# A change to a kernel

A Trainium2 kernel in raw Bass. Each change is traced through the code before it is run; then its result is given, and at the end why.

## The inputs

From the reference program:

~~~python
D_MODEL = 1024
BATCH = 1
SEQ = 256
DEPTH = 1
DEC_BATCH = 8
DEC_SEQ = 4
PAST_LEN = 2048
PAGE_SIZE = 128
D_MIX = D_MODEL
SSD_WIDTH = D_MIX // 2
SSD_HEAD_DIM = 64
SSD_HEADS = SSD_WIDTH // SSD_HEAD_DIM
SSD_GROUPS = 2
HEADS_PER_GROUP = SSD_HEADS // SSD_GROUPS
D_STATE = 128
CONV_W = 4
CONV_DIM = SSD_WIDTH + 2 * SSD_GROUPS * D_STATE
SSD_CHUNK = 128
MLP_WIDTH = D_MIX - SSD_WIDTH
MLP_HEADS = 8
MLP_HEAD_DIM = MLP_WIDTH // MLP_HEADS
MLP_CHUNK = 128
IN_DIM = SSD_WIDTH + CONV_DIM + SSD_HEADS + 2 * MLP_WIDTH
N_EXPERTS = 32
TOP_K = 4
D_FF = D_MODEL
SWIGLU_LIMIT = 7.0
SWIGLU_ALPHA = 1.702
MOE_BLOCK = 128
PLE_DIM = 256
EPS = 1e-6
kernel_name = "hymba_ssd_chunkmlp_moe_step"
~~~

The reference program's inputs, by name, type and shape:

~~~text
x_prompt: float32 [1, 256, 1024]
x_sample: float32 [8, 4, 1024]
state_ssm: float32 [1, 8, 8, 64, 128]
state_conv: float32 [1, 8, 3, 1024]
p_prompt: float32 [1, 1, 256, 256]
p_sample: float32 [1, 8, 4, 256]
norm_mix_g: float32 [1, 1024]
w_in: float32 [1, 1024, 2568]
conv_w: float32 [1, 4, 1024]
conv_b: float32 [1, 1024]
dt_bias: float32 [1, 8]
a_log: float32 [1, 8]
d_skip: float32 [1, 8]
ssd_norm_g: float32 [1, 512]
v_norm_g: float32 [1, 512]
v_norm_b: float32 [1, 512]
w_spatial: float32 [1, 8, 128, 128]
b_spatial: float32 [1, 8, 128]
mlp_out_g: float32 [1, 512]
w_out: float32 [1, 1024, 1024]
norm_moe_g: float32 [1, 1024]
w_router: float32 [1, 1024, 32]
b_router: float32 [1, 32]
w_up: float32 [1, 32, 1024, 2048]
b_up: float32 [1, 32, 2048]
w_down: float32 [1, 32, 1024, 1024]
b_down: float32 [1, 32, 1024]
norm_ple_g: float32 [1, 1024]
w_ple_gate: float32 [1, 1024, 1024]
w_ple_proj: float32 [1, 256, 1024]
norm_final_g: float32 [1024]
~~~

## The kernel

This version passes the check below. Parts that the changes do not touch are left out, as marked.

~~~python
from contextlib import ExitStack
import concourse.bass as bass
from concourse import mybir
ALU = mybir.AluOpType
ACT = mybir.ActivationFunctionType
AX_X = mybir.AxisListType.X
F32 = mybir.dt.float32
BF16 = mybir.dt.bfloat16
I32 = mybir.dt.int32
P = 128
D = 1024
KD = D // P
T_PROMPT, B_S, L_S = 256, 8, 4
T_S = B_S * L_S
T = T_PROMPT + T_S
ROWS = [128, 128, T_S]
TOK = [slice(0, 128), slice(128, 256), slice(256, T)]
NCH = 3
ORDER = (2, 0, 1)
SSD, HEADS, HD, GROUPS, HPG, N_ST = 512, 8, 64, 2, 4, 128
CONV = 1024
MLP, MHEADS, MHD = 512, 8, 64
NE, TOPK, FF = 32, 4, 1024
PLE = 256
CAP = 64
PASSES = -(-T // CAP)
NCOL = PASSES * NE + 2
LIMIT, ALPHA, EPS = 7.0, 1.702, 1e-6
NEG = -1e30
BIG = 3e38
def plan_psum():
    both = [(c, hf) for c in range(NCH) for hf in range(2)]
    jobs = [("par", 2, None)]
# ... lines 34 to 50 left out
    few, more = (7, 6, 5), (5, 6, 7, 0, 1, 2)
# ... lines 52 to 54 left out
    turned = lambda c: [(("mT", c, 0), 1, more), (("mT", c, 1), 1, more)]
    jobs += turned(2) + [(("lg", 2), 1, more)]
    jobs += turned(0) + [(("pT", k), 1, more) for k in range(2)] + [(("lg", 0), 1, more), (("pp", 2), 2, more)]
    jobs += turned(1) + [(("pp", 0, 0), 1, more), (("lg", 1), 1, more), (("pp", 0, 1), 1, more), ("pos", 4, more)]
    jobs += [(("pp", 1, 0), 1, 3), (("pp", 1, 1), 1, 4), ("end_moe", 0, None)]
    jobs += [(("nT", c, hf), 1, b + hf) for c, b in ((2, 0), (0, 3), (1, 5)) for hf in range(2)]
    jobs += [(("pg", 2), 2, 7)] + [(("pg", c, hf), 1, 3 * c + hf) for c in range(2) for hf in range(2)]
    place, full, free, turn = {}, [0] * 8, [0] * 8, {}
    for name, reads, bank in jobs:
# ... lines 64 to 74 left out
def build(nc, I, O):
    PS = plan_psum()
    ctx = ExitStack()
    with ctx:
        def sb(name, shape, dt=F32):
            return ctx.enter_context(nc.sbuf_tensor(name, shape, dt))
        def semaphores(text):
            return {n: ctx.enter_context(nc.semaphore(n)) for n in text.split()}
# ... lines 83 to 86 left out
        ident, upper, strict, ones, negm = (sb(n, [P, P]) for n in ("ident", "upper", "strict", "ones", "negm"))
        upper_s, block_s, negm_s = (sb(n, [T_S, T_S]) for n in ("upper_s", "block_s", "negm_s"))
        seq_s = sb("seq_s", [T_S, B_S])
        rep4 = sb("rep4", [L_S, T_S])
        iota = sb("iota", [P, CAP])
        bias_ones = sb("bias_ones", [P, CAP], BF16)
        thr = sb("thr", [1, PASSES - 1])
        pf = sb("pf", [P, KD, 9])
        gmoe = sb("gmoe", [P, KD])
# ... lines 96 to 115 left out
        def view(at, *dims):
            n = 1
            for x in dims:
                n *= x
            v = arena[:, at:at + n]
            names = "abcd"[:len(dims)]
            return v.rearrange("p (%s) -> p %s" % (" ".join(names), " ".join(names)),
                               **dict(zip(names, dims))) if len(dims) > 1 else v
# ... lines 124 to 149 left out
        bsn = view(11008, P)
        lmat = [view(3840, HEADS, P), view(15872, HEADS, P)]
        lmat_s = view(19200, HEADS, T_S)[0:T_S]
        mbf = view(0, 4608).bitcast(BF16).rearrange("p (c t n) -> p c t n", c=NCH, t=3)
        mn = view(4608, NCH, D)
        sg, sl, sq = view(4608, 512), view(5120, 512), view(5632, 512)
        act_h = view(6144, 512)
# ... lines 157 to 161 left out
        sel = aT_flat[:, 2048:2240].bitcast(BF16).rearrange("p (x c s) -> p x c s", x=2, c=NCH)
        pos_t, gate_t = view(15872, NCH, NCOL), view(16358, NCH, NCOL)
        lgt, mrep, msk, gat, ex, prk = (view(16844 + 120 * n, NCH, 40) for n in range(6))
# ... lines 165 to 167 left out
        pp = view(17916, NCH, D)
        w_pp = ring[:, 20480:22528].rearrange("p (k n) -> p k n", k=2)
        prows = ring[:, 22528:23296].rearrange("p (c n) -> p c n", c=NCH)
        pT = ring[:, 23296:23872].rearrange("p (k t) -> p k t", k=2)
        part_rows = [slice(T_S * n, T_S * n + 3) for n in range(4)]
        up_rows3, down_rows3 = [part_rows[n] for n in (1, 2, 3, 1)], [part_rows[n] for n in (2, 2, 3, 3)]
        b_up3 = [(h if x < 3 else pp)[up_rows3[x], 2, :].bitcast(BF16) for x in range(4)]
        b_down3 = [pp[down_rows3[x], 2, 512 * (x % 2):512 * (x % 2) + 512].bitcast(BF16) for x in range(4)]
        pgs = view(10240, NCH, D)
        hn = view(4608, NCH, D)
        gfin = view(7680, D)
# ... lines 179 to 185 left out
        N_TILES, UP_TILES, N_BUFS, BODY, MID = 6, 4, 8, 4, 4
        def buf(x, j):
            return (N_TILES * x + j) % N_BUFS
        def nth(q, x, j):
            return (BODY * N_TILES // N_BUFS) * q + (N_TILES * x + j) // N_BUFS + 1
        def tile_of(x, j):
            r = buf(x, j)
            return ring[:, 4096 * r:4096 * (r + 1)] if r < N_TILES else view(7680 + 4096 * (r - N_TILES), 4096)
        def up_cols(x, j, a, hf, n):
            cols = tile_of(x, j)[:, 2048 * a + 1024 * hf:2048 * a + 1024 * hf + 1024]
            return cols.rearrange("p (q m w) -> p q m w", m=2, w=4)[:, :, n, :]
        bank = [ctx.enter_context(nc.psum_tensor(f"bank{b}", [P, 512], F32)) for b in range(8)]
        bup_split = nc.dram_tensor("bup_split", [3, NE, 2 * FF + D], BF16, kind="Internal").ap()
        bank_full = [ctx.enter_context(nc.semaphore(f"bank_full{b}")) for b in range(8)]
        bank_free = [ctx.enter_context(nc.semaphore(f"bank_free{b}")) for b in range(8)]
        S = semaphores(
            "a_ok ach act_ready aex_ok anexp a0_free a0_full a1_free a1_full bmask_ok brow_in bs_in bup_in "
            "bup_parts bup_stored cmask_ok consts conv_ok cv_out dec_in dt dt_in dtabs dtadd dtexp dtln "
            "eac_ok end_moe fin_ss fss g_ok g_ready gex gf_in gl_ok h0_in h0t_used hf_out hfin hss ident_ok "
            "lexp m1_ok m2_ok m3_ok m_ok mask_ok mbf_zero mix_done mix_ok mn_ok moe_done mss ngm_ok npass_ok "
            "ns_out pads par_in pb_in pch pg_sig pg_sum pr_in r1_ok rs_p_ok sel_ok sig_ready sumsq tables "
            "u_in up_free up_full v_in v_out vch vgb_in vinit vn_ok w_used wmask wo_half wo_in wrt_in wsp_in "
            "gm_in xact_ok xdtd_ok xn_ok xt_full xt_ready y_full y_ok y_out ygs yn_ok yo_ok ysb_ok z_in")
        xbc_in = [ctx.enter_context(nc.semaphore(f"xbc_in{q}")) for q in range(4)]
        x_in = [ctx.enter_context(nc.semaphore(f"x_in{c}")) for c in range(NCH)]
        bias_in = [ctx.enter_context(nc.semaphore(f"bias_in{x}")) for x in range(BODY)]
        pw_in = [ctx.enter_context(nc.semaphore(f"pw_in{q}")) for q in range(2)]
        w_full = [ctx.enter_context(nc.semaphore(f"w_full{s}")) for s in range(N_BUFS)]
        s_full = [ctx.enter_context(nc.semaphore(f"s_full{s}")) for s in range(2)]
        s_free = [ctx.enter_context(nc.semaphore(f"s_free{s}")) for s in range(2)]
        SCATTER = [(2, None), (0, 0), (0, 1), (1, 0), (1, 1)]
        S_JOBS = [3, 2]
        S_READS = [4, 2]
        S_BASE = 8
        def filled(eng, name):
            b, full, _, _ = PS[name]
            eng.wait_ge(bank_full[b], full)
            return bank[b]
        def stored(eng, name):
            b, _, _, after = PS[name]
            eng.wait_ge(bank_free[b], after)
        def scatter_reads(j):
            return sum(2 if SCATTER[m][0] == 2 else 1 for m in range(j % 2, j + 1, 2))
        def experts_done(eng, n_pass, c):
            for j, (cj, _) in enumerate(SCATTER):
                if cj == c:
                    left = S_READS[j % 2] - scatter_reads(j)
                    eng.wait_ge(s_free[j % 2], n_pass * (NE // 2 * S_READS[j % 2]) - left + S_BASE)
        def freed(name):
            return bank_free[PS[name][0]]
        BANK_END = PS["end_moe"]
        N_CONST = 10
        CH = [(c, hf) for c in range(NCH) for hf in range(2)]
        hs3 = lambda ap: ap.rearrange("p (h d) -> p h d", d=HD)
        def over(ap, shape):
            return ap.unsqueeze(2).to_broadcast(shape)
        block = ctx.enter_context(nc.Block())
        @block.sync
        def _(sp):
# ... lines 245 to 275 left out
            def up_rows(ap, j):
                return ap[256 * j:256 * j + 256, :].rearrange("(p a) n -> p (a n)", a=2)
            def down_rows(ap, j):
                return ap[512 * j:512 * j + 512, :].rearrange("(p b) n -> p (b n)", b=4)
            def fetch_tile(e, x, j):
                w = I["w_up"][0] if j < UP_TILES else I["w_down"][0]
                w = w[e] if isinstance(e, int) else w[bass.ds(e, 1)].rearrange("e r n -> (e r) n")
                src = up_rows(w, j) if j < UP_TILES else down_rows(w, j - UP_TILES)
                sp.dma_start(tile_of(x, j), src).then_inc(w_full[buf(x, j)], 16)
            def fetch_bias(e, x):
                parts = bup_split[:, bass.ds(e, 1), :].rearrange("t a n -> (t a) n")
                sp.dma_start(b_up3[x], parts[:, 0:2 * FF]).then_inc(bias_in[x], 16)
                sp.dma_start(b_down3[x], parts[:, 2 * FF:]).then_inc(bias_in[x], 16)
            for j, job in ((2, "zuv2"), (4, ("v", 1)), (3, ("u", 1))):
                b, full, _, _ = PS[job]
                sp.wait_ge(bank_full[b], full)
# ... lines 292 to 300 left out
            sp.wait_ge(bank_full[b], full)
            fetch_tile(0, 0, 1)
            sp.wait_ge(S["mix_done"], 1)
            fetch_bias(0, 0)
            fetch_bias(1, 1)
            b, full, _, _ = PS[("pp", 1, 1)]
            sp.wait_ge(bank_full[b], full)
            fetch_tile(0, 0, 5)
            def fetch(i, e, x, js=range(N_TILES)):
                for j in js:
                    before, k = (i - 2, j + 4) if j < 2 else (i - 1, j - 2)
                    if k < 3:
                        sp.wait_ge(S["w_used"], 4 * before + k + 1)
                    elif k == 3:
                        sp.wait_ge(S["up_full"], 2 * before + 2)
                    elif k == 4:
                        sp.wait_ge(S["w_used"], 4 * before + 4)
                    else:
                        sp.wait_ge(S["y_full"], before + 2)
                    if j == 0:
                        fetch_bias(e, x)
                    fetch_tile(e, x, j)
            fetch(1, 1, 1, range(2, N_TILES))
            for x in range(2, BODY):
                fetch(x, x, x)
            with sp.Fori(1, NE // BODY) as q:
                for x in range(BODY):
                    fetch(BODY * q + x, BODY * q + x, x)
            sp.wait_ge(S["npass_ok"], 1)
            n_pass = sp.value_load(npi[0:1, 0:1], min_val=1, max_val=PASSES)
            with sp.If(n_pass > 1):
# ... lines 332 to 353 left out
        def _(pool):
            n_done = [0]
            def step(ins):
                n_done[0] += 1
                ins.then_inc(S["pch"], 1)
                pool.wait_ge(S["pch"], n_done[0])
# ... lines 360 to 380 left out
            step(pool.affine_select(out=upper_s[:, :], in_=block_s[:, :], compare_op=ALU.is_ge, fill=0.0,
                                    base=0, pattern=[[1, T_S]], channel_multiplier=-1))
            pool.tensor_scalar(negm_s[:, :], upper_s[:, :], -1.0, -NEG, ALU.add, ALU.mult).then_inc(S["consts"], 1)
            step(pool.affine_select(out=seq_s[:, :], in_=ones[0:T_S, 0:B_S], compare_op=ALU.is_ge, fill=0.0, base=0,
                                    pattern=[[-L_S, B_S]], channel_multiplier=1))
            pool.affine_select(out=seq_s[:, :], in_=seq_s[:, :], compare_op=ALU.is_ge, fill=0.0, base=L_S - 1,
                               pattern=[[L_S, B_S]], channel_multiplier=-1).then_inc(S["consts"], 1)
            step(pool.memset(rep4[:, :], 0.0))
            r4 = rep4[:, :].rearrange("p (b s) -> p b s", b=B_S)
            pool.affine_select(out=r4, in_=r4, compare_op=ALU.not_equal, fill=1.0, base=0,
                               pattern=[[0, B_S], [1, L_S]], channel_multiplier=-1).then_inc(S["consts"], 1)
            pool.iota(iota[:, :], pattern=[[1, CAP]], base=0, channel_multiplier=0,
                      allow_small_or_imprecise_dtypes=True).then_inc(S["consts"], 1)
            pool.memset(bias_ones[:, :], 1.0).then_inc(S["consts"], 1)
            pool.iota(thr[:, :], pattern=[[CAP, PASSES - 1]], base=CAP, channel_multiplier=0,
                      allow_small_or_imprecise_dtypes=True).then_inc(S["consts"], 1)
            one_m = ones[:, 0:T_S].unsqueeze(1).to_broadcast([P, B_S, T_S])
            step(pool.affine_select(out=seqm, in_=one_m, compare_op=ALU.is_ge, fill=0.0, base=0,
                                    pattern=[[-L_S, B_S], [1, T_S]], channel_multiplier=0))
            pool.affine_select(out=seqm, in_=seqm, compare_op=ALU.is_ge, fill=0.0, base=L_S - 1,
                               pattern=[[L_S, B_S], [-1, T_S]], channel_multiplier=0).then_inc(S["consts"], 1)
            pool.wait_ge(S["wsp_in"], 16)
            pool.affine_select(out=wsp, in_=wsp, compare_op=ALU.is_ge, fill=0.0, base=0,
                               pattern=[[0, MHEADS], [-1, P]], channel_multiplier=1).then_inc(S["wmask"], 1)
            pool.wait_ge(S["bup_in"], 32)
            step(pool.tensor_copy(bup_p[:, 0, :], bup_f))
            step(pool.tensor_tensor(bup_r, bup_f, bup_p[:, 0, :], ALU.subtract))
# ... lines 408 to 437 left out
                .then_inc(S["pr_in"], 16)
            pool.dma_start(prows[0:T_S, 2, :], I["p_sample"][0].rearrange("b s d -> (b s) d")).then_inc(S["pr_in"], 16)
            pool.wait_ge(S["mix_done"], 1)
            pool.memset(mbf[:, 2, :, :], 0.0).then_inc(S["mbf_zero"], 1)
            pool.memset(lgt, BIG).then_inc(S["tables"], 1)
            for table, value in ((top4, BIG), (gat, 0.0), (prk, 0.0), (pos_t, -1.0), (gate_t, 0.0)):
                pool.memset(table, value).then_inc(S["tables"], 1)
# ... lines 445 to 449 left out
        def _(pe):
            def open_bank(name):
                b, _, before, _ = PS[name]
                if before:
                    pe.wait_ge(bank_free[b], before)
                return bank[b]
            def close_bank(name, mm):
                mm.then_inc(bank_full[PS[name][0]], 1)
# ... lines 458 to 463 left out
            def transposed(name, src, c, k0=0):
                o = open_bank(name)
                for j in range(4):
                    k = k0 + j
                    mm = pe.transpose(o[:, j * ROWS[c]:(j + 1) * ROWS[c]], src[0:ROWS[c], c, k * P:(k + 1) * P],
                                      ident[0:ROWS[c], 0:ROWS[c]])
                close_bank(name, mm)
# ... lines 471 to 560 left out
            def project_step(tag, n, c, k):
                if k == 0:
                    pe.wait_ge(S[tag + "_in"], 16)
                    open_bank((tag, c))
                mm = pe.matmul(bank[PS[(tag, c)][0]][:, :], aT[:, k, TOK[c]], w_zuv[n][:, k, :],
                               start=(k == 0), stop=(k == KD - 1))
                if k == KD - 1:
                    close_bank((tag, c), mm)
            def project(tag, n, c):
                for k in range(KD):
                    project_step(tag, n, c, k)
# ... lines 572 to 603 left out
            def y_diag(c):
                stored(pe, ("cb", c))
                o = open_bank(("yd", c))
                for hh in range(HEADS):
                    lt = lmat[c][:, hh, :] if c < 2 else lmat_s[:, hh, :]
                    mm = pe.matmul(o[0:ROWS[c], hh * HD:(hh + 1) * HD], lt, xdt[0:ROWS[c], c, hh * HD:(hh + 1) * HD],
                                   start=True, stop=True)
                close_bank(("yd", c), mm)
# ... lines 612 to 625 left out
            def h0_rows(b):
                o = open_bank(("h0T", b))
                for t in range(4):
                    mm = pe.transpose(o[:, t * P:(t + 1) * P], h0[:, b, t, :], ident[:, :])
                close_bank(("h0T", b), mm)
# ... lines 631 to 677 left out
            def out_product(c):
                stored(pe, ("cat", c, 1))
                rows_product("wo", c, w_o, range(4, 8), first=False, split=True)
            def turn_rows(n, c):
                pe.wait_ge(S["mn_ok"], n + 1)
                transposed(("mT", c, 0), mn, c)
                transposed(("mT", c, 1), mn, c, 4)
            def logits(c):
                stored(pe, ("mT", c, 0))
                stored(pe, ("mT", c, 1))
                o = open_bank(("lg", c))
                for k in range(KD):
                    mm = pe.matmul(o[0:ROWS[c], 0:NE], aT[:, k, TOK[c]], wrt[:, k, :],
                                   start=(k == 0), stop=(k == KD - 1))
                close_bank(("lg", c), mm)
# ... lines 693 to 727 left out
            pe.wait_ge(bank_free[2], BANK_END[1][2])
            def gather(x):
                for d in range(KD):
                    for c in range(NCH):
                        for t in range(3):
                            mm = pe.matmul(bank[2][:, CAP * d:CAP * d + CAP], mbf[:, c, t, 2 * P * (d // 2) + d % 2:2 * P * (d // 2 + 1):2],
                                           sel[:, x, c, :], start=(c == 0 and t == 0), stop=(c == 2 and t == 2))
                mm.then_inc(S["xt_full"], 1)
            pe.wait_ge(S["m3_ok"], 3)
            pe.wait_ge(S["sel_ok"], 1)
            gather(0)
# ... lines 739 to 741 left out
            for sem in s_full:
                pe.sem_inc(sem, S_BASE)
            def scatter(m, jobs):
                for j in jobs:
                    c, hf = SCATTER[j]
                    before = scatter_reads(j - 2) if j >= 2 else 0
                    pe.wait_ge(s_free[j % 2], S_READS[j % 2] * m + before + S_BASE)
                    o = bank[5 + j % 2]
                    for f in ((hf,) if c < 2 else (0, 1)):
                        mm = pe.matmul(o[:, :] if c < 2 else o[T_S * f:T_S * f + T_S, :], gselT[:, TOK[c]],
                                       ysb[:, 512 * f:512 * f + 512], start=True, stop=True)
                    mm.then_inc(s_full[j % 2], 1)
            def expert(q, x, add_before):
                i, m, odd = BODY * q + x, 2 * q + x // 2, x % 2
                pe.wait_ge(S["up_free"], 2 * i + 1)
                pe.wait_ge(bias_in[x], 32 * q + 32)
                for n in range(2):
                    for hf in range(2):
                        pe.matmul(bank[n][CAP * hf:CAP * hf + CAP, :], bias_ones[up_rows3[x], :],
                                  b_up3[x][:, 1024 * hf:1024 * hf + 1024]
                                  .rearrange("p (q m w) -> p q m w", m=2, w=4)[:, :, n, :], start=True, stop=False)
                pe.wait_ge(S["xt_ready"], i + 1)
                for j in range(UP_TILES):
# ... lines 765 to 786 left out
                for n in range(2):
                    if n == 0:
                        pe.wait_ge(S["a0_free"], i + 1)
                    else:
                        pe.wait_ge(S["a1_free"], 3 * m + 2 * odd + 1)
                    pe.wait_ge(S["act_ready"], 2 * i + 2 + n)
                    for b in range(2):
                        mm = pe.transpose(bank[7 if n else 3][:, b * P:(b + 1) * P],
                                          act_h[:, 256 * n + b:256 * n + 256:2], ident[:, :])
                    mm.then_inc(S["a1_full"] if n else S["a0_full"], 1)
                pe.wait_ge(S["ysb_ok"], 2 * i + 1)
                for hf in range(2):
                    pe.matmul(bank[4][CAP * hf:CAP * hf + CAP, :], bias_ones[down_rows3[x], :],
                              b_down3[x][:, 512 * hf:512 * hf + 512], start=True, stop=False)
                pe.wait_ge(S["a0_free"], i + 2)
                for k in range(8):
                    t, b = divmod(k, 4)
                    if b == 0:
                        pe.wait_ge(w_full[buf(x, UP_TILES + t)], 16 * nth(q, x, UP_TILES + t))
                    if k == 2:
                        pe.wait_ge(S["a1_free"], 3 * m + 2 * odd + 2)
                    for hf in range(2):
                        mm = pe.matmul(bank[4][CAP * hf:CAP * hf + CAP, :], actT[:, b, t, :],
# ... lines 810 to 812 left out
                        mm.then_inc(S["y_full"], 1)
                    elif k == 3:
                        mm.then_inc(S["w_used"], 1)
            for x in range(BODY):
                expert(0, x, x == 2)
            with pe.Fori(1, MID) as q:
                for x in range(BODY):
                    expert(q, x, x % 2 == 0)
            pe.wait_ge(S["npass_ok"], 1)
            n_pass = pe.value_load(npi[0:1, 0:1], min_val=1, max_val=PASSES)
            with pe.Fori(MID, n_pass * (NE // BODY)) as q:
# ... lines 824 to 826 left out
            scatter(n_pass * (NE // 2) - 1, range(5))
            pe.wait_ge(S["moe_done"], 1)
            for c in ORDER:
                transposed(("nT", c, 0), h, c)
# ... lines 831 to 842 left out
        def _(act):
            n_done = [0]
            def step(ins):
                n_done[0] += 1
                ins.then_inc(S["ach"], 1)
                act.wait_ge(S["ach"], n_done[0])
# ... lines 849 to 859 left out
            def squares(scratch, src, sums, sem, n):
                if n:
                    act.wait_ge(S[sem], n)
                act.activation(scratch, src, ACT.Square, accum_out=sums).then_inc(S[sem], 1)
# ... lines 864 to 873 left out
            def store_xbc(t):
                o = filled(act, ("xbc", t))
                act.activation(xp[:, t, 3:T_PROMPT + 3], o[:, 0:T_PROMPT], ACT.Copy).then_inc(freed(("xbc", t)), 1)
                act.activation(xps[:, t, 3:, :], o[:, T_PROMPT:T].rearrange("p (b s) -> p s b", b=B_S), ACT.Copy)\
                   .then_inc(freed(("xbc", t)), 1)
# ... lines 879 to 927 left out
            def gelu(name, c, dst):
                o = filled(act, (name, c))
                act.activation(dst[:, c, :], o[:, :], ACT.Gelu_apprx_tanh).then_inc(freed((name, c)), 1)
# ... lines 931 to 948 left out
            for n, c in enumerate(ORDER):
                r = slice(0, ROWS[c])
                act.wait_ge(S["mix_ok"], n + 1)
                squares(junk[r, :], us[r, c, :], ss_m[r, c:c + 1], "mss", n)
            jh = pp[:, 0, :]
            def row_squares(n):
                c = ORDER[n]
                r = slice(0, ROWS[c])
                for job in ([("wo", 2)] if c == 2 else [("wo", c, 0), ("wo", c, 1)]):
                    stored(act, job)
                squares(jh[r, :], h[r, c, :], ss_o[r, c:c + 1], "hss", n)
            def part(n, k):
                c = ORDER[n]
                r = slice(0, ROWS[c])
                src, before, done = ((mn, "mn_ok", "m1_ok"), (mn, "r1_ok", "m2_ok"))[k]
                act.wait_ge(S[before], n + 1)
                act.activation(mbf[r, c, k, :], src[r, c, :], ACT.Copy).then_inc(S[done], 1)
            def gate_exp(n):
                c = ORDER[n]
                r = slice(0, ROWS[c])
                act.wait_ge(S["ngm_ok"], n + 1)
                act.activation(ex[r, c, 0:NE], lgt[r, c, 0:NE], ACT.Exp, bias=top4[r, c, 7:8]).then_inc(S["gex"], 1)
            def evacuate(tag, c, dst, f, scale=1.0):
                r = slice(0, ROWS[c])
                for hf in range(2):
                    o = filled(act, (tag, 2) if c == 2 else (tag, c, hf))
                    at = T_S * hf if c == 2 else 0
                    job = (tag, 2) if c == 2 else (tag, c, hf)
                    act.activation(dst[r, c, 512 * hf:512 * hf + 512], o[at:at + ROWS[c], :], f, scale=scale)\
                       .then_inc(freed(job), 1)
            row_squares(0)
            act.wait_ge(S["mbf_zero"], 1)
            part(0, 0)
            row_squares(1)
            part(1, 0)
            part(0, 1)
            row_squares(2)
            for k in range(2):
                o = filled(act, ("pT", k))
                act.activation(pT[:, k, :], o[:, 0:T], ACT.Copy).then_inc(freed(("pT", k)), 1)
            part(2, 0)
            evacuate("pp", 2, pp, ACT.Copy)
# ... lines 991 to 997 left out
            for sem in (S["a0_free"], S["a1_free"], S["ysb_ok"]):
                act.sem_inc(sem, 1)
            def expert(q, x):
                i, m, odd = BODY * q + x, 2 * q + x // 2, x % 2
                act.wait_ge(S["act_ready"], 2 * i + 1)
                for n in range(2):
                    act.wait_ge(S["g_ready"], 2 * i + 1 + n)
                    act.activation(sq[:, 256 * n:256 * n + 256], sg[:, 256 * n:256 * n + 256], ACT.Sigmoid,
                                   scale=ALPHA).then_inc(S["sig_ready"], 1)
                if odd:
                    act.wait_ge(S["a1_full"], 3 * m + 2)
                    act.activation(gselT, bank[7][:, 0:T], ACT.Copy).then_inc(S["a1_free"], 1)
                act.wait_ge(S["y_full"], i + 1)
                act.wait_ge(S["a0_full"], i + 1)
                act.activation(actT[:, 0:2, :, :].rearrange("p f a s -> p (f a s)"), bank[3][:, 0:2 * P], ACT.Copy)\
                   .then_inc(S["a0_free"], 1)
                act.wait_ge(S["a1_full"], 3 * m + 2 * odd + 1)
                act.activation(actT[:, 2:4, :, :].rearrange("p f a s -> p (f a s)"), bank[7][:, 0:2 * P], ACT.Copy)\
                   .then_inc(S["a1_free"], 1)
                act.wait_ge(S["y_full"], i + 2)
                act.activation(ysb[CAP * odd:CAP * odd + CAP, 0:512], bank[4][0:CAP, :], ACT.Copy)\
                   .then_inc(S["ysb_ok"], 1)
# ... lines 1020 to 1052 left out
        def _(dve):
            n_done = [0]
            def put(ins):
                n_done[0] += 1
                ins.then_inc(S["vch"], 1)
                return n_done[0]
            def after(n):
                dve.wait_ge(S["vch"], n)
            def step(ins):
                after(put(ins))
# ... lines 1063 to 1097 left out
            def turned(tag, g, order):
                for c, hf in order:
                    o = filled(dve, (tag, c, hf))
                    n = ROWS[c]
                    tt(aT[:, 4 * hf:4 * hf + 4, TOK[c]], o[:, 0:4 * n].rearrange("p (k t) -> p k t", k=4),
                       over(pf[:, 4 * hf:4 * hf + 4, g], [P, 4, n]), ALU.mult).then_inc(freed((tag, c, hf)), 1)
# ... lines 1104 to 1107 left out
                def tap(n, j):
                    return xp[:, t, j:j + T_PROMPT] if n == 0 else xps[:, t, j:j + L_S, :]
# ... lines 1110 to 1144 left out
            dve.tensor_copy(hs3(aex[0:T_S, :]), over(av[0:T_S, 2, :], [T_S, HEADS, HD])).then_inc(S["aex_ok"], 1)
# ... lines 1146 to 1210 left out
            def add_diagonal(c):
                r = slice(0, ROWS[c])
                o = filled(dve, ("yd", c))
                tt(xs[r, c, :], xs[r, c, :], o[r, :], ALU.add).then_inc(freed(("yd", c)), 1)
                stored(dve, ("yd", c))
# ... lines 1216 to 1265 left out
            def new_states(ts):
                for t in ts:
                    for bh in range(2):
                        o = filled(dve, ("ns", t, bh))
                        for j in range(4):
                            b = 4 * bh + j
                            stt(h0[:, b, t, :], h0[:, b, t, :], decs[:, t, b:b + 1], o[:, j * P:(j + 1) * P],
                                ALU.mult, ALU.add).then_inc(freed(("ns", t, bh)), 1)
# ... lines 1274 to 1303 left out
            def residual(n):
                c = ORDER[n]
                r = slice(0, ROWS[c])
                for m in range(2 if c == 2 else 1):
                    for hf in range(2):
                        job = ("wo", 2) if c == 2 else ("wo", c, hf)
                        at = T_S * (2 * m + hf) if c == 2 else 0
                        o = filled(dve, job)
                        if m:
                            dve.wait_ge(freed(job), PS[job][2] + 1 + hf)
                        part = h[r, c, 512 * hf:512 * hf + 512]
                        tt(part, part, o[at:at + ROWS[c], :], ALU.add).then_inc(freed(job), 1)
            def normalise(n):
                c = ORDER[n]
                r = slice(0, ROWS[c])
                dve.wait_ge(S["hss"], n + 1)
                rstd(rs_o[:, c:c + 1], ss_o[:, c:c + 1], D)
                ts(mn[r, c, :], h[r, c, :], rs_o[r, c:c + 1], None, ALU.mult).then_inc(S["mn_ok"], 1)
            def rest(n, k):
                c = ORDER[n]
                r = slice(0, ROWS[c])
                if k == 1:
                    dve.wait_ge(S["m1_ok"], n + 1)
                    tt(mn[r, c, :], mn[r, c, :], mbf[r, c, 0, :], ALU.subtract).then_inc(S["r1_ok"], 1)
                else:
                    dve.wait_ge(S["m2_ok"], n + 1)
                    tt(mbf[r, c, 2, :], mn[r, c, :], mbf[r, c, 1, :], ALU.subtract).then_inc(S["m3_ok"], 1)
            def choose(n):
                c = ORDER[n]
                r = slice(0, ROWS[c])
                o = filled(dve, ("lg", c))
                tt(lgt[r, c, 0:NE], o[r, 0:NE], brow[r, :], ALU.add).then_inc(freed(("lg", c)), 1)
                stored(dve, ("lg", c))
                step(dve.max(top8[r, c, :], lgt[r, c, 0:NE]))
                step(dve.tensor_copy(top4[r, c, 0:4], top8[r, c, 0:4]))
                step(dve.match_replace(mrep[r, c, :], top4[r, c, :], lgt[r, c, :], -BIG))
                tt(msk[r, c, 0:NE], mrep[r, c, 0:NE], lgt[r, c, 0:NE], ALU.not_equal).then_inc(S["mask_ok"], 1)
                ts(top4[r, c, 7:8], top8[r, c, 0:1], -1.0, None, ALU.mult).then_inc(S["ngm_ok"], 1)
            dve.wait_ge(S["v_out"], 16)
            dve.wait_ge(S["hf_out"], 16)
# ... lines 1344 to 1362 left out
            rest(2, 2)
            dve.wait_ge(S["mask_ok"], 3)
            o = filled(dve, "pos")
            for c in range(NCH):
                r = slice(0, ROWS[c])
                stt(prk[r, c, 0:NE], o[r, NE * c:NE * c + NE], 1.0, msk[r, c, 0:NE], ALU.add, ALU.mult)\
                    .then_inc(freed("pos"), 1)
            dve.tensor_reduce(npf[0:1, 0:1], o[0:1, 3 * NE:4 * NE], AX_X, ALU.max).then_inc(freed("pos"), 1)
            stored(dve, "pos")
            def places(p):
                return put(ts(pos_t[:, :, NE * p:NE * p + NE], prk[:, :, 0:NE], float(-1 - CAP * p), None, ALU.add))
            def pick(x, i):
                at = pos_t[:, :, bass.ds(i, 1)].to_broadcast([P, NCH, CAP])
                tt(sel[:, x, :, :], iota[:, :].unsqueeze(1).to_broadcast([P, NCH, CAP]), at, ALU.is_equal)\
                    .then_inc(S["sel_ok"], 1)
# ... lines 1378 to 1381 left out
            step(ts(npf[0:1, 6:7], npf[0:1, 5:6], 1.0, None, ALU.add))
            dve.tensor_copy(npi[:, :], npf[0:1, 6:7]).then_inc(S["npass_ok"], 1)
            for n, c in enumerate(ORDER):
                r = slice(0, ROWS[c])
# ... lines 1386 to 1395 left out
            def gathered(x, n):
                dve.wait_ge(S["xt_full"], n)
                tt(xT[:, x, :, :], bank[2][:, :].rearrange("p (k s) -> p k s", k=KD), over(gmoe[:, :], [P, KD, CAP]),
                   ALU.mult).then_inc(S["xt_ready"], 1)
            dve.wait_ge(S["gm_in"], 16)
            gathered(0, 1)
            dve.wait_ge(S["tables"], 7)
            for sem in (S["up_free"], S["act_ready"]):
# ... lines 1404 to 1406 left out
            def add_pair(m):
                for j, (c, hf) in enumerate(SCATTER):
                    r = slice(0, ROWS[c])
                    dve.wait_ge(s_full[j % 2], S_JOBS[j % 2] * m + j // 2 + 1 + S_BASE)
                    for n, f in enumerate((hf,) if c < 2 else (0, 1)):
                        part = h[r, c, 512 * f:512 * f + 512]
                        at = T_S * f if c == 2 else 0
                        before = scatter_reads(j - 2) if j >= 2 else 0
                        dve.wait_ge(s_free[j % 2], S_READS[j % 2] * m + before + n + S_BASE)
                        tt(part, part, bank[5 + j % 2][at:at + ROWS[c], :], ALU.add).then_inc(s_free[j % 2], 1)
            def expert(q, x, add_before):
                i, m, odd = BODY * q + x, 2 * q + x // 2, x % 2
                pick(1 - odd, i + 1)
                dve.wait_ge(S["sel_ok"], i + 1)
                tt(gsel[:, :, CAP * odd:CAP * odd + CAP], sel[:, odd, :, :],
                   gate_t[:, :, bass.ds(i, 1)].to_broadcast([P, NCH, CAP]), ALU.mult).then_inc(S["g_ok"], 1)
                if add_before:
                    add_pair(m - 1)
                for n in range(2):
                    dve.wait_ge(S["up_full"], 2 * i + 1 + n)
                    cols = bank[n][:, :].rearrange("p (f two) -> p f two", two=2)
                    half = slice(256 * n, 256 * n + 256)
                    ts(sg[:, half], cols[:, :, 0], LIMIT, None, ALU.min).then_inc(S["g_ready"], 1)
                    ts(sl[:, half], cols[:, :, 1], LIMIT, -LIMIT, ALU.min, ALU.max).then_inc(S["up_free"], 1)
                    dve.wait_ge(S["up_free"], 2 * i + 2 + n)
                    stt(sl[:, half], sl[:, half], 1.0, sg[:, half], ALU.add, ALU.mult).then_inc(S["gl_ok"], 1)
                    dve.wait_ge(S["gl_ok"], 2 * i + 1 + n)
                    dve.wait_ge(S["sig_ready"], 2 * i + 1 + n)
                    tt(act_h[:, half], sl[:, half], sq[:, half], ALU.mult).then_inc(S["act_ready"], 1)
                gathered(1 - odd, i + 2)
                dve.wait_ge(S["y_full"], i + 2)
                dve.tensor_copy(ysb[CAP * odd:CAP * odd + CAP, 512:1024], bank[4][CAP:2 * CAP, :]).then_inc(S["ysb_ok"], 1)
# ... lines 1439 to 1458 left out
            def gated(n):
                c = ORDER[n]
                r = slice(0, ROWS[c])
                for hf in range(2):
                    half = slice(512 * hf, 512 * hf + 512)
                    if c == 2:
                        dve.wait_ge(S["pg_sig"], hf + 1)
                    else:
                        stored(dve, ("pg", c, hf))
                    step(tt(pgs[r, c, half], pgs[r, c, half], pp[r, c, half], ALU.mult))
                    tt(h[r, c, half], h[r, c, half], pgs[r, c, half], ALU.add).then_inc(S["hfin"], 1)
            def final(n):
                c = ORDER[n]
                r = slice(0, ROWS[c])
                dve.wait_ge(S["fin_ss"], 2 * n + 2)
                step(tt(ss_f[:, c:c + 1], ss_f[:, c:c + 1], ss_f2[:, c:c + 1], ALU.add))
                rstd(rs_f[:, c:c + 1], ss_f[:, c:c + 1], D)
                for hf in range(2):
                    half = slice(512 * hf, 512 * hf + 512)
                    stt(yout[r, c, half], h[r, c, half], rs_f[r, c:c + 1], gfin[r, half], ALU.mult, ALU.mult)\
                        .then_inc(S["yo_ok"], 1)
# ... lines 1480 to 1495 left out
_INS = ["x_prompt", "x_sample", "state_ssm", "state_conv", "p_prompt", "p_sample", "norm_mix_g", "w_in", "conv_w",
# ... lines 1497 to 1499 left out
_OUTS = [("y_prompt", (1, T_PROMPT, D)), ("y_sample", (B_S, L_S, D)),
# ... lines 1501 to 1503 left out
def kernel(**inputs):
# ... lines 1505 to 1509 left out
    for name in _INS:
        a = _np.ascontiguousarray(inputs[name])
        arrays[f"in_{name}_dram"] = a
        ins[name] = nc.dram_tensor(f"in_{name}_dram", a.shape, mybir.dt.from_np(a.dtype), kind="ExternalInput").ap()
    for name, shape in _OUTS:
        outs[name] = nc.dram_tensor(f"out_{name}_dram", shape, F32, kind="ExternalOutput").ap()
# ... lines 1516 to 1519 left out
~~~

## The check

Each version is built for the chip and then run in the instruction-level simulator with its race detector on. The run must end, and the outputs must be finite and agree with the reference within bounds. A version can fail by a data race, a semaphore race, a deadlock, NaN or inf, wrong values, a read of memory that it has not written, or a refusal by the build. The simulator fills memory that was never written with NaN and refuses most reads of bytes that still belong to an earlier tile.

## Change 1, to the kernel above

~~~diff
--- before.py
+++ after.py
@@ -55,7 +55,7 @@
     turned = lambda c: [(("mT", c, 0), 1, more), (("mT", c, 1), 1, more)]
     jobs += turned(2) + [(("lg", 2), 1, more)]
     jobs += turned(0) + [(("pT", k), 1, more) for k in range(2)] + [(("lg", 0), 1, more), (("pp", 2), 2, more)]
-    jobs += turned(1) + [(("pp", 0, 0), 1, more), (("lg", 1), 1, more), (("pp", 0, 1), 1, more), ("pos", 4, more)]
+    jobs += turned(1) + [(("pp", 0, 0), 1, more), (("lg", 1), 1, more), (("pp", 0, 1), 1, more), ("pos", 6, more)]
     jobs += [(("pp", 1, 0), 1, 3), (("pp", 1, 1), 1, 4), ("end_moe", 0, None)]
     jobs += [(("nT", c, hf), 1, b + hf) for c, b in ((2, 0), (0, 3), (1, 5)) for hf in range(2)]
     jobs += [(("pg", 2), 2, 7)] + [(("pg", c, hf), 1, 3 * c + hf) for c in range(2) for hf in range(2)]
@@ -89,7 +89,6 @@
         seq_s = sb("seq_s", [T_S, B_S])
         rep4 = sb("rep4", [L_S, T_S])
         iota = sb("iota", [P, CAP])
-        bias_ones = sb("bias_ones", [P, CAP], BF16)
         thr = sb("thr", [1, PASSES - 1])
         pf = sb("pf", [P, KD, 9])
         gmoe = sb("gmoe", [P, KD])
@@ -150,7 +149,12 @@
         bsn = view(11008, P)
         lmat = [view(3840, HEADS, P), view(15872, HEADS, P)]
         lmat_s = view(19200, HEADS, T_S)[0:T_S]
-        mbf = view(0, 4608).bitcast(BF16).rearrange("p (c t n) -> p c t n", c=NCH, t=3)
+        mbf = view(0, 3072).bitcast(BF16).rearrange("p (c t n) -> p c t n", c=2, t=3)
+        mbs = view(3072, 512).bitcast(BF16)
+        one_hot = negm[0:96, 0:NCOL // 2].bitcast(BF16)
+        chosen = upper[0:96, 0:CAP].bitcast(BF16).rearrange("p (x s) -> p x s", x=2)
+        b_up3 = view(3584, 1024).bitcast(BF16)[0:96]
+        b_down3 = view(20988, 512).bitcast(BF16)[0:96]
         mn = view(4608, NCH, D)
         sg, sl, sq = view(4608, 512), view(5120, 512), view(5632, 512)
         act_h = view(6144, 512)
@@ -169,10 +173,6 @@
         w_pp = ring[:, 20480:22528].rearrange("p (k n) -> p k n", k=2)
         prows = ring[:, 22528:23296].rearrange("p (c n) -> p c n", c=NCH)
         pT = ring[:, 23296:23872].rearrange("p (k t) -> p k t", k=2)
-        part_rows = [slice(T_S * n, T_S * n + 3) for n in range(4)]
-        up_rows3, down_rows3 = [part_rows[n] for n in (1, 2, 3, 1)], [part_rows[n] for n in (2, 2, 3, 3)]
-        b_up3 = [(h if x < 3 else pp)[up_rows3[x], 2, :].bitcast(BF16) for x in range(4)]
-        b_down3 = [pp[down_rows3[x], 2, 512 * (x % 2):512 * (x % 2) + 512].bitcast(BF16) for x in range(4)]
         pgs = view(10240, NCH, D)
         hn = view(4608, NCH, D)
         gfin = view(7680, D)
@@ -199,16 +199,15 @@
         bank_full = [ctx.enter_context(nc.semaphore(f"bank_full{b}")) for b in range(8)]
         bank_free = [ctx.enter_context(nc.semaphore(f"bank_free{b}")) for b in range(8)]
         S = semaphores(
-            "a_ok ach act_ready aex_ok anexp a0_free a0_full a1_free a1_full bmask_ok brow_in bs_in bup_in "
+            "a_ok ach act_ready bias_in oh_ok oh_tab aex_ok anexp a0_free a0_full a1_free a1_full bmask_ok brow_in bs_in bup_in "
             "bup_parts bup_stored cmask_ok consts conv_ok cv_out dec_in dt dt_in dtabs dtadd dtexp dtln "
             "eac_ok end_moe fin_ss fss g_ok g_ready gex gf_in gl_ok h0_in h0t_used hf_out hfin hss ident_ok "
-            "lexp m1_ok m2_ok m3_ok m_ok mask_ok mbf_zero mix_done mix_ok mn_ok moe_done mss ngm_ok npass_ok "
+            "lexp m1_ok m2_ok m3_ok m_ok mask_ok mix_done mix_ok mn_ok moe_done mss ngm_ok npass_ok "
             "ns_out pads par_in pb_in pch pg_sig pg_sum pr_in r1_ok rs_p_ok sel_ok sig_ready sumsq tables "
             "u_in up_free up_full v_in v_out vch vgb_in vinit vn_ok w_used wmask wo_half wo_in wrt_in wsp_in "
             "gm_in xact_ok xdtd_ok xn_ok xt_full xt_ready y_full y_ok y_out ygs yn_ok yo_ok ysb_ok z_in")
         xbc_in = [ctx.enter_context(nc.semaphore(f"xbc_in{q}")) for q in range(4)]
         x_in = [ctx.enter_context(nc.semaphore(f"x_in{c}")) for c in range(NCH)]
-        bias_in = [ctx.enter_context(nc.semaphore(f"bias_in{x}")) for x in range(BODY)]
         pw_in = [ctx.enter_context(nc.semaphore(f"pw_in{q}")) for q in range(2)]
         w_full = [ctx.enter_context(nc.semaphore(f"w_full{s}")) for s in range(N_BUFS)]
         s_full = [ctx.enter_context(nc.semaphore(f"s_full{s}")) for s in range(2)]
@@ -234,7 +233,7 @@
         def freed(name):
             return bank_free[PS[name][0]]
         BANK_END = PS["end_moe"]
-        N_CONST = 10
+        N_CONST = 9
         CH = [(c, hf) for c in range(NCH) for hf in range(2)]
         hs3 = lambda ap: ap.rearrange("p (h d) -> p h d", d=HD)
         def over(ap, shape):
@@ -282,10 +281,6 @@
                 w = w[e] if isinstance(e, int) else w[bass.ds(e, 1)].rearrange("e r n -> (e r) n")
                 src = up_rows(w, j) if j < UP_TILES else down_rows(w, j - UP_TILES)
                 sp.dma_start(tile_of(x, j), src).then_inc(w_full[buf(x, j)], 16)
-            def fetch_bias(e, x):
-                parts = bup_split[:, bass.ds(e, 1), :].rearrange("t a n -> (t a) n")
-                sp.dma_start(b_up3[x], parts[:, 0:2 * FF]).then_inc(bias_in[x], 16)
-                sp.dma_start(b_down3[x], parts[:, 2 * FF:]).then_inc(bias_in[x], 16)
             for j, job in ((2, "zuv2"), (4, ("v", 1)), (3, ("u", 1))):
                 b, full, _, _ = PS[job]
                 sp.wait_ge(bank_full[b], full)
@@ -301,8 +296,9 @@
             sp.wait_ge(bank_full[b], full)
             fetch_tile(0, 0, 1)
             sp.wait_ge(S["mix_done"], 1)
-            fetch_bias(0, 0)
-            fetch_bias(1, 1)
+            parts = bup_split.rearrange("t e n -> (t e) n")
+            sp.dma_start(b_up3, parts[:, 0:2 * FF]).then_inc(S["bias_in"], 16)
+            sp.dma_start(b_down3, parts[:, 2 * FF:]).then_inc(S["bias_in"], 16)
             b, full, _, _ = PS[("pp", 1, 1)]
             sp.wait_ge(bank_full[b], full)
             fetch_tile(0, 0, 5)
@@ -317,8 +313,6 @@
                         sp.wait_ge(S["w_used"], 4 * before + 4)
                     else:
                         sp.wait_ge(S["y_full"], before + 2)
-                    if j == 0:
-                        fetch_bias(e, x)
                     fetch_tile(e, x, j)
             fetch(1, 1, 1, range(2, N_TILES))
             for x in range(2, BODY):
@@ -391,7 +385,6 @@
                                pattern=[[0, B_S], [1, L_S]], channel_multiplier=-1).then_inc(S["consts"], 1)
             pool.iota(iota[:, :], pattern=[[1, CAP]], base=0, channel_multiplier=0,
                       allow_small_or_imprecise_dtypes=True).then_inc(S["consts"], 1)
-            pool.memset(bias_ones[:, :], 1.0).then_inc(S["consts"], 1)
             pool.iota(thr[:, :], pattern=[[CAP, PASSES - 1]], base=CAP, channel_multiplier=0,
                       allow_small_or_imprecise_dtypes=True).then_inc(S["consts"], 1)
             one_m = ones[:, 0:T_S].unsqueeze(1).to_broadcast([P, B_S, T_S])
@@ -438,7 +431,12 @@
                 .then_inc(S["pr_in"], 16)
             pool.dma_start(prows[0:T_S, 2, :], I["p_sample"][0].rearrange("b s d -> (b s) d")).then_inc(S["pr_in"], 16)
             pool.wait_ge(S["mix_done"], 1)
-            pool.memset(mbf[:, 2, :, :], 0.0).then_inc(S["mbf_zero"], 1)
+            step(pool.memset(one_hot[:, :], 0.0))
+            for t in range(3):
+                r = slice(NE * t, NE * t + NE)
+                pool.tensor_copy(one_hot[r, 0:PASSES * NE].rearrange("p (n e) -> p n e", n=PASSES),
+                                 ident[r, r].unsqueeze(1).to_broadcast([NE, PASSES, NE])).then_inc(S["oh_tab"], 1)
+                pool.wait_ge(S["oh_tab"], t + 1)
             pool.memset(lgt, BIG).then_inc(S["tables"], 1)
             for table, value in ((top4, BIG), (gat, 0.0), (prk, 0.0), (pos_t, -1.0), (gate_t, 0.0)):
                 pool.memset(table, value).then_inc(S["tables"], 1)
@@ -728,10 +726,13 @@
             pe.wait_ge(bank_free[2], BANK_END[1][2])
             def gather(x):
                 for d in range(KD):
-                    for c in range(NCH):
+                    cols = slice(2 * P * (d // 2) + d % 2, 2 * P * (d // 2 + 1), 2)
+                    out = bank[2][:, CAP * d:CAP * d + CAP]
+                    pe.matmul(out, mbs[0:96, cols], sel[0:96, x, 2, :], start=True, stop=False)
+                    for c in range(2):
                         for t in range(3):
-                            mm = pe.matmul(bank[2][:, CAP * d:CAP * d + CAP], mbf[:, c, t, 2 * P * (d // 2) + d % 2:2 * P * (d // 2 + 1):2],
-                                           sel[:, x, c, :], start=(c == 0 and t == 0), stop=(c == 2 and t == 2))
+                            mm = pe.matmul(out, mbf[:, c, t, cols], sel[:, x, c, :], start=False,
+                                           stop=(c == 1 and t == 2))
                 mm.then_inc(S["xt_full"], 1)
             pe.wait_ge(S["m3_ok"], 3)
             pe.wait_ge(S["sel_ok"], 1)
@@ -754,11 +755,11 @@
             def expert(q, x, add_before):
                 i, m, odd = BODY * q + x, 2 * q + x // 2, x % 2
                 pe.wait_ge(S["up_free"], 2 * i + 1)
-                pe.wait_ge(bias_in[x], 32 * q + 32)
+                pe.wait_ge(S["oh_ok"], i + 1)
                 for n in range(2):
                     for hf in range(2):
-                        pe.matmul(bank[n][CAP * hf:CAP * hf + CAP, :], bias_ones[up_rows3[x], :],
-                                  b_up3[x][:, 1024 * hf:1024 * hf + 1024]
+                        pe.matmul(bank[n][CAP * hf:CAP * hf + CAP, :], chosen[:, odd, :],
+                                  b_up3[:, 1024 * hf:1024 * hf + 1024]
                                   .rearrange("p (q m w) -> p q m w", m=2, w=4)[:, :, n, :], start=True, stop=False)
                 pe.wait_ge(S["xt_ready"], i + 1)
                 for j in range(UP_TILES):
@@ -796,8 +797,8 @@
                     mm.then_inc(S["a1_full"] if n else S["a0_full"], 1)
                 pe.wait_ge(S["ysb_ok"], 2 * i + 1)
                 for hf in range(2):
-                    pe.matmul(bank[4][CAP * hf:CAP * hf + CAP, :], bias_ones[down_rows3[x], :],
-                              b_down3[x][:, 512 * hf:512 * hf + 512], start=True, stop=False)
+                    pe.matmul(bank[4][CAP * hf:CAP * hf + CAP, :], chosen[:, odd, :],
+                              b_down3[:, 512 * hf:512 * hf + 512], start=True, stop=False)
                 pe.wait_ge(S["a0_free"], i + 2)
                 for k in range(8):
                     t, b = divmod(k, 4)
@@ -813,6 +814,7 @@
                         mm.then_inc(S["y_full"], 1)
                     elif k == 3:
                         mm.then_inc(S["w_used"], 1)
+            pe.wait_ge(S["bias_in"], 32)
             for x in range(BODY):
                 expert(0, x, x == 2)
             with pe.Fori(1, MID) as q:
@@ -960,9 +962,11 @@
             def part(n, k):
                 c = ORDER[n]
                 r = slice(0, ROWS[c])
-                src, before, done = ((mn, "mn_ok", "m1_ok"), (mn, "r1_ok", "m2_ok"))[k]
+                before, done = (("mn_ok", "m1_ok"), ("r1_ok", "m2_ok"))[k]
+                rk = slice(T_S * k, T_S * k + T_S) if c == 2 else r
+                dst = mbs[rk, :] if c == 2 else mbf[r, c, k, :]
                 act.wait_ge(S[before], n + 1)
-                act.activation(mbf[r, c, k, :], src[r, c, :], ACT.Copy).then_inc(S[done], 1)
+                act.activation(dst, mn[rk, c, :], ACT.Copy).then_inc(S[done], 1)
             def gate_exp(n):
                 c = ORDER[n]
                 r = slice(0, ROWS[c])
@@ -977,7 +981,7 @@
                     act.activation(dst[r, c, 512 * hf:512 * hf + 512], o[at:at + ROWS[c], :], f, scale=scale)\
                        .then_inc(freed(job), 1)
             row_squares(0)
-            act.wait_ge(S["mbf_zero"], 1)
+            act.wait_ge(S["mix_done"], 1)
             part(0, 0)
             row_squares(1)
             part(1, 0)
@@ -1322,12 +1326,15 @@
             def rest(n, k):
                 c = ORDER[n]
                 r = slice(0, ROWS[c])
+                r1 = slice(T_S, 2 * T_S) if c == 2 else r
                 if k == 1:
                     dve.wait_ge(S["m1_ok"], n + 1)
-                    tt(mn[r, c, :], mn[r, c, :], mbf[r, c, 0, :], ALU.subtract).then_inc(S["r1_ok"], 1)
+                    tt(mn[r1, c, :], mn[r, c, :], mbs[r, :] if c == 2 else mbf[r, c, 0, :], ALU.subtract)\
+                        .then_inc(S["r1_ok"], 1)
                 else:
                     dve.wait_ge(S["m2_ok"], n + 1)
-                    tt(mbf[r, c, 2, :], mn[r, c, :], mbf[r, c, 1, :], ALU.subtract).then_inc(S["m3_ok"], 1)
+                    tt(mbs[2 * T_S:3 * T_S, :] if c == 2 else mbf[r, c, 2, :], mn[r1, c, :],
+                       mbs[r1, :] if c == 2 else mbf[r, c, 1, :], ALU.subtract).then_inc(S["m3_ok"], 1)
             def choose(n):
                 c = ORDER[n]
                 r = slice(0, ROWS[c])
@@ -1365,12 +1372,15 @@
             o = filled(dve, "pos")
             for c in range(NCH):
                 r = slice(0, ROWS[c])
-                stt(prk[r, c, 0:NE], o[r, NE * c:NE * c + NE], 1.0, msk[r, c, 0:NE], ALU.add, ALU.mult)\
-                    .then_inc(freed("pos"), 1)
+                for t in range(3 if c == 2 else 1):
+                    stt(prk[T_S * t:T_S * t + ROWS[c], c, 0:NE], o[r, NE * c:NE * c + NE], 1.0, msk[r, c, 0:NE],
+                        ALU.add, ALU.mult).then_inc(freed("pos"), 1)
             dve.tensor_reduce(npf[0:1, 0:1], o[0:1, 3 * NE:4 * NE], AX_X, ALU.max).then_inc(freed("pos"), 1)
             stored(dve, "pos")
             def places(p):
                 return put(ts(pos_t[:, :, NE * p:NE * p + NE], prk[:, :, 0:NE], float(-1 - CAP * p), None, ALU.add))
+            def choose_bias(x, i):
+                dve.tensor_copy(chosen[:, x, :], one_hot[:, bass.ds(i, 1)].to_broadcast([96, CAP])).then_inc(S["oh_ok"], 1)
             def pick(x, i):
                 at = pos_t[:, :, bass.ds(i, 1)].to_broadcast([P, NCH, CAP])
                 tt(sel[:, x, :, :], iota[:, :].unsqueeze(1).to_broadcast([P, NCH, CAP]), at, ALU.is_equal)\
@@ -1397,6 +1407,8 @@
                 dve.wait_ge(S["xt_full"], n)
                 tt(xT[:, x, :, :], bank[2][:, :].rearrange("p (k s) -> p k s", k=KD), over(gmoe[:, :], [P, KD, CAP]),
                    ALU.mult).then_inc(S["xt_ready"], 1)
+            dve.wait_ge(S["oh_tab"], 3)
+            choose_bias(0, 0)
             dve.wait_ge(S["gm_in"], 16)
             gathered(0, 1)
             dve.wait_ge(S["tables"], 7)
@@ -1417,6 +1429,7 @@
             def expert(q, x, add_before):
                 i, m, odd = BODY * q + x, 2 * q + x // 2, x % 2
                 pick(1 - odd, i + 1)
+                choose_bias(1 - odd, i + 1)
                 dve.wait_ge(S["sel_ok"], i + 1)
                 tt(gsel[:, :, CAP * odd:CAP * odd + CAP], sel[:, odd, :, :],
                    gate_t[:, :, bass.ds(i, 1)].to_broadcast([P, NCH, CAP]), ALU.mult).then_inc(S["g_ok"], 1)
~~~

### Trace

1. Hunks in order.
- `plan_psum`: "pos" goes from 4 reads to 6.
- `bias_ones` is removed, and with it one `consts` increment; `N_CONST` goes from 10 to 9.
- `mbf` shrinks to c=0,1 at arena 0..3072. New views: `mbs` 3072..3584, `b_up3` 3584..4608, `b_down3` 20988..21500, `one_hot` on `negm`, `chosen` on `upper`.
- Old bias views in `h` and `pp` are removed.
- Semaphores: `bias_in` becomes a single one; `oh_ok` and `oh_tab` are new; `mbf_zero` is gone.
- sync: two bias DMAs once, with no fetch per expert.
- pool: `one_hot` is built after `mix_done` in place of the `mbf` memset.
- PE: `gather` uses `mbs` with K=96; the bias matmuls use `chosen`.
- ACT: `part` takes the c=2 rows at 32*k and waits on `mix_done`.
- DVE: `rest` moves rows, `prk` is written three times for c=2, and `choose_bias` is new.

2. Shapes. T=288, so PASSES=5 and NCOL=162. `negm[0:96, 0:81]` as BF16 gives 162 columns. `upper[0:96, 0:64]` gives 128, split into 2 by 64. `mbf` is 3072 words, or 6144 BF16, which is 2*3*1024. `mbs` holds 1024, `b_up3` 2048 = 2*FF, and `b_down3` 1024 = D. The arena pieces 0, 3072, 3584 and 4608 abut `mn` at 4608 with no overlap. `pp` ends at 17916+3072=20988, where `b_down3` starts. The arena width and some views are left out, so its end at 21500 cannot be tested here.

3. "pos" count. For c=0 and c=1 there is one `stt` each, for c=2 three, then one reduce: 1+1+3+1=6. The plan says 6, so `stored(dve, "pos")` and later users of that bank agree.

4. Constants. One `memset(...).then_inc(S["consts"], 1)` disappears and `N_CONST` falls by one. The waits that use it match.

5. Is `mbf_zero` still needed by anyone? Its printed waiter was ACT before `part(0, 0)`, now replaced by `act.wait_ge(S["mix_done"], 1)`. The old memset itself followed `mix_done`, so ACT waits for no more than before. The zeros served c=2 rows 32..127. The new `gather` reads only `mbs[0:96]`, so the question is whether all 96 rows are written.

6. `mbs` for c=2 (n=0). `part(0,0)` writes rows 0:32 from `mn[0:32]`. `rest` k=1 writes `mn[32:64]` = `mn[0:32]` - `mbs[0:32]` after `m1_ok` 1. `part(0,1)` reads `mn[32:64]` after `r1_ok` 1 and writes `mbs[32:64]`. `rest` k=2 reads rows 32:64 of both after `m2_ok` 1 and writes `mbs[64:96]`, giving `m3_ok`. All 96 rows are written, and PE waits `m3_ok` 3. Both SBUF inputs of each DVE instruction start in one quadrant (0 and 0, then 32 and 32). The hang described in the Trainium skill's page "VectorE: DVE Perf Modes" needs two inputs in different quadrants, so an output at another quadrant does not raise it.

7. Could the write to `mn[32:64,2]` hit older data still being read? DVE waits `m1_ok`, which ACT gives only after `mix_done`, so it follows the mixing stage. PE's transposes read `src[0:ROWS[c]]`, rows 0:32 only, and those rows are no longer overwritten in place.

8. Selection rows. `prk` rows 0:32, 32:64 and 64:96 for c=2 hold the same values; rows 96 up keep the memset 0, which becomes -1 or lower and matches no `iota`. So `sel[0:96, x, 2, :]` picks the same token in each of the three parts, and one K=96 matmul sums them. `start=True` moves to that matmul; six more accumulate and `stop` is on c=1, t=2. The eight d groups share bank 2 but run one after another, and a later clear removes bits, not data, as the PSUM page of the Trainium skill states. Do the duplicates leak into `gsel`? `gat`, from which `gate_t` is filled, is memset to 0 and its printed fill loop begins with `r = slice(0, ROWS[c])`, so the product there is 0. Part of that fill is left out.

9. `one_hot`. Pool memsets it with `step`, then for t=0,1,2 copies `ident[r, r]`, a 32x32 identity, five times into columns 0..159, waiting `oh_tab` each time. Columns 160 and 161 stay 0. Are `negm` readers finished? `mix_done` already guarded pool writes over `lmat[0]` (3840..4608) and `lmat[1]` (via `lgt` at 16844), which are products of the mask stage. The instructions that read `negm` are not printed.

10. `chosen` overwriting `upper`. DVE's first write comes after `filled(dve, "pos")`, so PE's work through the rank matmul is complete. Any SSD use precedes that.

11. `chosen` slots by hand. `choose_bias(0,0)` gives `oh_ok` 1; PE expert 0 waits 1. DVE expert 0 writes slot 1, column 1, giving `oh_ok` 2; PE expert 1 waits 2. DVE expert 1 writes slot 0: is PE expert 0's down-bias read done? DVE expert 0 ended with `wait_ge(S["y_full"], 2)`, the end of PE expert 0, whose last matmul follows the bias one; matmuls complete in program order. In a middle trip, i=17 writes slot 0 after `y_full` 18, the end of expert 16. In the last, i=159 reads column 160, below 162, a zero column never consumed. No overlap remains.

12. Bias values. Source rows are "(t e)", so row 32t+e is part t of expert e. Column i of `one_hot` has ones at e, 32+e and 64+e with e = i mod 32. The K=96 matmul adds the three parts, as the K=3 ones did. Output [64, 512] at partition 0 or 64 is unchanged. Stationary and moving both begin at partition 0.

13. Bias DMAs. Both follow `mix_done`; their increments total 32 and PE waits 32, the full count of both. Nothing rewrites 3584..4608 in the printed loop: `sg` starts at 4608 and tiles at 7680. `bup_split` was read at this same point before, by `fetch_bias(0, 0)`, so its store wait, if printed lines omit it, sits earlier.

14. Sync loop. `fetch` keeps `e` and `x`, and no printed `fetch_bias` call remains. The removed waits on `bias_in[x]` went with their increments. `oh_ok`, `oh_tab` and `bias_in` each have one kind of incrementer and only monotone waits.

15. Weighing. No fault is found. The riskiest new access is DVE's rewrite of `chosen`, closed by `dve.wait_ge(S["y_full"], i + 2)` of the previous expert. What remains open is unseen: the arena end for `b_down3`, and the last readers of `negm`. The forecast is a pass.

Verdict before the run: it passes the check (chance of passing: 82 in 100).

### Result

The version passed the check. It also gave the right result on a Trainium2 chip.

## Why change 1 passed

A near version failed with a data race:

~~~text
RaceCondition: Serialization hazard (Pool instruction with Q7 core 0 writing SBUF partitions 32-47 then Pool instruction with Q7 core 2 writing SBUF partitions 32-47): the earlier instruction is Pool instruction #53 and engine Pool is only synchronized with Pool instructions through #51 when the current instruction issues; two Q7 cores both reading, or both writing, the same 16 SBUF partitions at the same time can corrupt data and hang the Pool engine (seen on trn2 hardware). Make the Pool engine wait for the earlier instruction's completion before it issues the current one.
Earlier instruction:
[cut]
~~~

From that version to this one:

~~~diff
--- before.py
+++ after.py
@@ -437,4 +437,5 @@
                 pool.tensor_copy(one_hot[r, 0:PASSES * NE].rearrange("p (n e) -> p n e", n=PASSES),
                                  ident[r, r].unsqueeze(1).to_broadcast([NE, PASSES, NE])).then_inc(S["oh_tab"], 1)
+                pool.wait_ge(S["oh_tab"], t + 1)
             pool.memset(lgt, BIG).then_inc(S["tables"], 1)
             for table, value in ((top4, BIG), (gat, 0.0), (prk, 0.0), (pos_t, -1.0), (gate_t, 0.0)):
~~~

The place most easily broken is Pool's `one_hot` build. Each `pool.tensor_copy(one_hot[r, ...])` starts at partition 0, 32 or 64, and Q7 cores count from the operand's start. At t=1 core 0 therefore writes partitions 32-47. An instruction starting at 0 serves those partitions with core 2.

`step(pool.memset(one_hot[:, :], 0.0))` covers the side before the copies. `pool.wait_ge(S["oh_tab"], t + 1)` covers the side after: all three copies have completed before `pool.memset(lgt, BIG)`.

The near version lacks only that wait. Its message has core 0 writing 32-47 in #53, then core 2 writing 32-47, with Pool synchronised through #51. Counted from the code, #51 is likely the stepped memset, #53 the t=1 copy, and the unnamed later instruction the `lgt` memset. The two write different bytes. The deciding rule, from the message, is that two cores must not both write the same 16 partitions at once. The Trainium skill's GPSIMD page adds that consecutive Pool instructions are no barrier between cores and asks for a wait on the producer's semaphore, there for a stale read. The t=2 copy (core 0 on 64-79) would meet core 4 in the same way; not run separately.

The trace in hindsight. The forecast was right. Step 9 decides it, though only in passing: it quotes Pool "waiting `oh_tab` each time" without asking what the wait prevents. The core-to-partition shift at starts 32 and 64 was never tested, and step 15 named the rewrite of `chosen` as riskiest instead. The counts hold on recounting: 1+1+3+1=6 reads of "pos", five passes, 162 columns, and slot 0 free at i=17 after `y_full` 18. Steps 2 and 9 rested on left-out lines for the arena's end and the last readers of `negm`. The pass settles both for this build and simulation, and the chip run gave the right result.

To carry over. When Pool compute instructions with different start partitions follow one another, work out which Q7 core serves each 16 partitions and look for a completion wait between them, even if they touch different bytes.
